# A change to a kernel

A Trainium2 kernel in Tile. Each change is traced through the code before it is run; then its result is given, and at the end why.

## The inputs

From the reference program:

~~~python
D_MODEL = 1024
BATCH = 1
SEQ = 512
DEPTH = 2
GRID_W = 64
CTX_LEN = 256
N_MOD = 9
D_FF = 2816
ALPHA = (2 * DEPTH) ** 0.25
BETA = (8 * DEPTH) ** -0.25
EPS = 1e-6
A_HEADS = 6
A_KV_HEADS = 2
HEAD_DIM = 64
ROPE_THETA = 10000.0
Q_BLOCK = 128
HY_WIDTH = 256
HY_EMB = 33
HY_BANDS = (HY_EMB - 1) // 2
HY_ORDER = 64
HY_TARGET = 1e-2
HY_FAST = 0.3
HY_SLOW = 1.5
C_HEADS = 6
C_Q_LORA = 256
C_KV_LORA = 128
C_NOPE = 64
C_ROPE = 32
C_V = 64
A_WIDTH = A_HEADS * HEAD_DIM
C_WIDTH = C_HEADS * C_V
D_MIX = A_WIDTH + HY_WIDTH + C_WIDTH
A_COLS = (A_HEADS + 2 * A_KV_HEADS) * HEAD_DIM
B_COLS = 3 * HY_WIDTH
C_COLS = C_Q_LORA + C_KV_LORA + C_ROPE
P_IN = A_COLS + B_COLS + C_COLS
kernel_name = "hybrid_parallel_gqa_hyena_mla_block"
~~~

The reference program's inputs, by name, type and shape:

~~~text
x: float32 [1, 512, 1024]
c: float32 [1, 1024]
ctx: float32 [1, 256, 1024]
c_ctx: float32 [1024]
ada_w: float32 [2, 1024, 9216]
ada_b: float32 [2, 9216]
ffn1_w_gu: float32 [2, 1024, 5632]
ffn1_w_down: float32 [2, 2816, 1024]
ffn2_w_gu: float32 [2, 1024, 5632]
ffn2_w_down: float32 [2, 2816, 1024]
ln_g: float32 [2, 3, 1024]
ln_b: float32 [2, 3, 1024]
w_in: float32 [2, 1024, 1824]
w_out: float32 [2, 1024, 1024]
a_q_norm: float32 [2, 64]
a_k_norm: float32 [2, 64]
hy_conv_w: float32 [2, 3, 768]
hy_conv_b: float32 [2, 768]
hy_f_w1: float32 [2, 33, 64]
hy_f_b1: float32 [2, 64]
hy_f_w2: float32 [2, 64, 64]
hy_f_b2: float32 [2, 64]
hy_f_w3: float32 [2, 64, 64]
hy_f_b3: float32 [2, 64]
hy_f_w4: float32 [2, 64, 512]
hy_f_freq: float32 [2, 64]
hy_bias: float32 [2, 256]
mla_q_norm: float32 [2, 256]
mla_kv_norm: float32 [2, 128]
mla_w_uq: float32 [2, 256, 576]
mla_w_ukv: float32 [2, 128, 768]
~~~

## The kernel

This version passes the check below. Parts that the changes do not touch are left out, as marked.

~~~python
import math
from contextlib import ExitStack
import numpy as np
import concourse.bass as bass
import concourse.tile as tile
from concourse import mybir
from concourse._compat import with_exitstack
from concourse.masks import make_identity
F32 = mybir.dt.float32
F32R = mybir.dt.float32r
I32 = mybir.dt.int32
AF = mybir.ActivationFunctionType
ALU = mybir.AluOpType
AX = mybir.AxisListType
PSUM = bass.MemoryType.PSUM
DRAM = bass.MemoryType.DRAM
L = 2
D = 1024
SEQ = 512
CTX = 256
NTOK = SEQ + CTX
NT = NTOK // 128
NLT = SEQ // 128
KT = D // 128
DFF = 2816
NF = DFF // 128
ALPHA = (2 * L) ** 0.25
EPS = 1e-6
PARTS = (6, 6, 4, 6)
MAGIC = 12582912.0
TWO_PI_1 = 6.28125
TWO_PI_2 = 0.0019350051879882812
TWO_PI_3 = 2.0 * math.pi - TWO_PI_1 - TWO_PI_2
U_BUFS = 18
W_BUFS = 12
RAW_BUFS = 3
TMP_BUFS = 4
class Core:
    def __init__(self, ctx, tc, a, out):
        self.tc, self.nc, self.a, self.out = tc, tc.nc, a, out
        pool = lambda name, bufs, **k: ctx.enter_context(tc.tile_pool(name=name, bufs=bufs, **k))
        self.cpool = pool("consts", 1)
        self.lpool = pool("layer", 1)
        self.hpool = pool("hid", 1)
        self.upool = pool("units", U_BUFS)
        self.wpool = pool("weights", W_BUFS)
        self.rpool = pool("raw", RAW_BUFS)
        self.tpool = pool("temps", TMP_BUFS)
        self.spool = pool("small", 8)
        self.dpool = pool("scratch", 1, space=DRAM)
        self.ppool = pool("psum", 4, space=PSUM)
        self.n = 0
        self.flip = 0
        nc = self.nc
        self.H = self.hpool.tile([128, KT, NTOK], F32R, tag="Hhi", name="Hhi")
        self.Hl = self.hpool.tile([128, KT, NTOK], F32R, tag="Hlo", name="Hlo")
        self.ident = self.const([128, 128], "ident")
        make_identity(nc, self.ident)
        self.ones = self.const([128, 128], "ones")
        nc.gpsimd.memset(self.ones, 1.0)
    def nm(self, s):
        self.n += 1
        return f"{s}_{self.n}"
    def const(self, shape, tag, dt=F32, pool=None):
        return (pool or self.cpool).tile(shape, dt, tag=tag, name=self.nm(tag))
    def unit(self, dt=F32):
        return self.upool.tile([128, 1024], dt, tag="u", name=self.nm("u"))
    def tmp(self):
        return self.tpool.tile([128, 1024], F32, tag="t", name=self.nm("t"))
    def small(self, n=32):
        return self.spool.tile([128, 32], F32, tag="s", name=self.nm("s"))[:, :n]
    def ps(self):
        return self.ppool.tile([128, 1024], F32, tag="p", name=self.nm("p"))
    def load(self, dst, src):
        self.nc.sync.dma_start(dst, src)
    def copy(self, out, in_):
        self.flip ^= 1
        if self.flip:
            self.nc.scalar.copy(out, in_)
        else:
            self.nc.vector.tensor_copy(out, in_)
    def weights(self, src, n, after=None):
        nc = self.nc
        raw = self.rpool.tile([128, 1024], F32, tag="r", name=self.nm("raw"))
        self.load(raw[:, :n], src)
        hi = self.wpool.tile([128, 1024], F32R, tag="w", name=self.nm("whi"))
        lo = self.wpool.tile([128, 1024], F32R, tag="w", name=self.nm("wlo"))
        if after is None:
            nc.scalar.copy(hi[:, :n], raw[:, :n])
        else:
            with self.tc.issue_after(after):
                nc.scalar.copy(hi[:, :n], raw[:, :n])
        nc.vector.tensor_tensor(lo[:, :n], raw[:, :n], hi[:, :n].bitcast(F32), ALU.subtract)
        return hi, lo
    def mm3(self, out, sh, sl, mh, ml, first, last):
        mm = self.nc.tensor.matmul
        mm(out, sh, mh, start=first, stop=False)
        mm(out, sh, ml, start=False, stop=False)
        return mm(out, sl, mh, start=False, stop=last)
    def split(self, hi, lo, src, scale=None):
        nc = self.nc
        if scale is None:
            nc.scalar.copy(hi, src)
            nc.vector.tensor_tensor(lo, src, hi.bitcast(F32), ALU.subtract)
        else:
            nc.scalar.activation(hi, src, AF.Copy, scale=scale)
            nc.vector.scalar_tensor_tensor(lo, src, scale, hi.bitcast(F32), ALU.mult, ALU.subtract)
    def rsqrt(self, y, v, t):
        ts, tt = self.nc.vector.tensor_scalar, self.nc.vector.tensor_tensor
        stt = self.nc.vector.scalar_tensor_tensor
        one = v.shape[-1] == 1
        def vyy(t):
            if one:
                stt(t, v, y, y, ALU.mult, ALU.mult)
            else:
                tt(t, v, y, ALU.mult)
                tt(t, t, y, ALU.mult)
# ... lines 118 to 132 left out
    def norm_stats(self, x):
        nc = self.nc
        st = self.small(24)
# ... lines 136 to 142 left out
        return r[:, 1:2], r[:, 3:4]
    def pre(self, l, j, x, kind, rescale=True):
        nc = self.nc
        rstd, nmr = self.norm_stats(x)
        hn = self.tmp()
        nc.scalar.activation(hn, x, AF.Identity, bias=nmr, scale=rstd)
        if rescale:
            nc.gpsimd.tensor_scalar(x, x, ALPHA, None, ALU.mult)
        p = self.ps()
        for k in range(KT):
            nc.tensor.transpose(p[:, 128 * k:128 * k + 128], hn[:, 128 * k:128 * k + 128], self.ident)
        h = self.tmp()
        i = 0 if j < NLT else 1
        sh, sc = self.mcol[l][kind], self.mcol[l][kind + 1]
        for k in range(KT):
            nc.scalar.activation(h[:, 128 * k:128 * k + 128], p[:, 128 * k:128 * k + 128], AF.Identity,
                                 bias=sh[:, k, i:i + 1], scale=sc[:, k, i:i + 1])
        h = h.rearrange("p (k t) -> p k t", k=KT)
        hi, lo = self.H[:, :, 128 * j:128 * j + 128], self.Hl[:, :, 128 * j:128 * j + 128]
        nc.scalar.copy(hi, h)
        nc.vector.tensor_tensor(lo, h, hi.bitcast(F32), ALU.subtract)
    def post(self, j, P, acc, c0, gate, gb):
        nc = self.nc
        t = self.tmp()
        n = D - c0
        nc.vector.tensor_tensor(t[:, :n], acc, gate[:, c0:], ALU.mult)
        nc.gpsimd.tensor_tensor(P[:, c0:], P[:, c0:], t[:, :n], ALU.add)
        rstd, nmr = self.norm_stats(P)
        nc.scalar.activation(P, P, AF.Identity, bias=nmr, scale=rstd)
        nc.gpsimd.tensor_tensor(P, P, gb[0], ALU.mult)
        nc.vector.tensor_tensor(P, P, gb[1], ALU.add)
    def gates(self, l, kind):
        g = []
        for i in range(2 if (l == 0 or kind == 2) else 1):
            t = self.unit()
            self.load(t, self.grow[l][kind][i].partition_broadcast(128))
            g.append(t)
        return g
    def gain(self, l, i):
        g, b = self.unit(), self.unit()
        self.load(g, self.a["ln_g"][l, i].partition_broadcast(128))
        self.load(b, self.a["ln_b"][l, i].partition_broadcast(128))
        return g, b
    def ada_setup(self):
        nc = self.nc
# ... lines 188 to 193 left out
        self.grow = [{k: self.dpool.tile([2, D], F32, tag=f"grow{l}{k}", name=f"grow{l}{k}") for k in (2, 5, 8)}
                     for l in range(L)]
    def ada(self, l, kind, big=False):
        nc = self.nc
        p = self.ps()
        for k in range(KT):
            w = self.unit() if big else self.rpool.tile([128, 1024], F32, tag="r", name=self.nm("adaw"))
            self.load(w, self.a["ada_w"][l, k, :, kind * D:(kind + 1) * D])
            for j in range(4):
                nc.tensor.matmul(p[32 * j:32 * j + 32, 0:256], self.cpad[:, k, :], w[:, 256 * j:256 * j + 256],
                                 start=k == 0, stop=k == KT - 1, tile_position=(0, 32 * j))
        m = self.tmp()
        self.load(m[:, 256:512], self.a["ada_b"][l, kind].unsqueeze(1).broadcast_to([4, 32, 256]))
        nc.vector.tensor_tensor(m[:, 0:256], p[:, 0:256], m[:, 256:512], ALU.add)
        if kind % 3 == 2:
            if kind != 5:
                nc.vector.tensor_scalar(m[:, 0:256], m[:, 0:256], 0.5, None, ALU.mult)
            for j in range(4):
                self.load(self.grow[l][kind][:, 256 * j:256 * j + 256], m[32 * j:32 * j + 2, 0:256])
            return
        q = self.ps()
        for h in range(2):
            nc.tensor.transpose(q[:, 128 * h:128 * h + 128], m[:, 128 * h:128 * h + 128], self.ident)
        src = q[:, 0:256].rearrange("p (h j r) -> p h j r", h=2, j=4)[:, :, :, 0:2]
        dst = self.mcol[l][kind].rearrange("p (j h) i -> p h j i", h=2)
        for h in range(2):
            nc.vector.tensor_scalar(dst[:, h], src[:, h], 1.0 if kind % 3 == 1 else 0.0, None, ALU.add)
    def ffn(self, l, s, ntok, P, fillers=()):
# ... lines 222 to 227 left out
        F = 0
        fillers = list(fillers)
        for pi, n in enumerate(PARTS):
            acts = []
            for f2 in range(0, n, 2):
                aLh, aLl = self.unit(F32R), self.unit(F32R)
                aC = None if lat_only else self.unit(F32R).rearrange("p (f s t) -> p f s t", f=2, s=2)
                wts, pc = [], None
                def lat(f):
                    gu = [self.weights(wgu[l, F + f2 + f, i], 1024) for i in range(2)]
                    wts.append(gu)
# ... lines 239 to 264 left out
            def stat(f, j):
                aLh, aLl, aC = acts[f // 2]
                if j < NLT:
                    c = 512 * (f % 2) + 128 * j
                    return aLh[:, c:c + 128], aLl[:, c:c + 128]
                c = 128 * (j - NLT)
                return aC[:, f % 2, 0, c:c + 128], aC[:, f % 2, 1, c:c + 128]
# ... lines 272 to 310 left out
            F += n
    def act(self, g, u, hi, lo, n):
        nc = self.nc
        t = self.tmp()[:, :n]
        nc.scalar.activation(t, g, AF.Silu)
        nc.vector.tensor_tensor(t, t, u, ALU.mult)
        nc.scalar.copy(hi, t)
        nc.gpsimd.tensor_tensor(lo, t, hi.bitcast(F32), ALU.subtract)
# ... lines 319 to 324 left out
        src, k = x[:33, :n], 33
# ... lines 326 to 384 left out
    def filter_setup(self):
# ... lines 386 to 392 left out
        for l, n in ((0, SEQ), (0, CTX), (1, SEQ)):
            self.spec[l, n] = self.dpool.tile([128, 2, 2 * n], F32, tag=f"spec{l}{n}", name=f"spec{l}{n}")
    def rms(self, ssq, n):
        w = ssq.shape[-1]
        v, y, t = self.small(w), self.small(w), self.small(w)
        self.nc.vector.tensor_scalar(v, ssq, 1.0 / n, EPS, ALU.mult, ALU.add)
        self.rsqrt(y, v, t)
        return y
    def head_norm(self, p, nh, dst):
        nc = self.nc
        sq = self.tmp()[:, :64 * nh]
        nc.scalar.activation(sq, p, AF.Square)
        ss = self.small(nh)
        nc.vector.tensor_reduce(ss, sq.rearrange("p (h d) -> p h d", h=nh), AX.X, ALU.add)
        r = self.rms(ss, 64)
        nc.vector.tensor_tensor(dst.rearrange("p (h d) -> p h d", h=nh), p.rearrange("p (h d) -> p h d", h=nh),
                                r.unsqueeze(2).broadcast_to([128, nh, 64]), ALU.mult)
    def rope(self, dst, src, nh, d, ct, st, t):
        gp = self.nc.gpsimd.tensor_tensor
        h2 = d // 2
        s = src.rearrange("p (h d) -> p h d", h=nh)
        tt = t.rearrange("p (h d) -> p h d", h=nh)
        bc = lambda x, n: x.unsqueeze(1).broadcast_to([128, nh, n])
        gp(tt[:, :, :h2], s[:, :, h2:], bc(st[:, :h2], h2), ALU.mult)
        gp(tt[:, :, h2:], s[:, :, :h2], bc(st[:, h2:], h2), ALU.mult)
        gp(s, s, bc(ct, d), ALU.mult)
        for x in dst:
            gp(x, s, tt, ALU.add)
# ... lines 421 to 432 left out
    def mix_setup(self):
        a = self.a
        self.ropeC = self.const([128, 2, NLT, 32], "ropeC")
        self.load(self.ropeC, a["ropeC"])
    def proj(self, l, name, nu, ku, n, toks, use):
        ws = [self.weights(self.a[name][l, i], ku * n) for i in range(nu)]
        for j in toks:
            p = self.ps()[:, :n]
            for k in range(KT):
                wh, wl = ws[k // ku]
                c = (k % ku) * n
                jj = slice(128 * j, 128 * j + 128)
                self.mm3(p, self.H[:, k, jj], self.Hl[:, k, jj], wh[:, c:c + n], wl[:, c:c + n], k == 0, k == KT - 1)
            use(j, p)
    def mix(self, l, need_ctx):
        nc, a, tc = self.nc, self.a, self.tc
        T = nc.tensor.transpose
        toks = range(NT)
        qtoks = range(NT if need_ctx else NLT)
        nq = len(qtoks)
        streams = ((0, NLT), (NLT, NT)) if need_ctx else ((0, NLT),)
        both = ((0, NLT), (NLT, NT))
        self.rope_tables(l)
        lc = lambda shape, tag, src: (lambda t: (self.load(t, src), t)[1])(self.const(shape, tag, pool=self.lpool))
        convw = lc([128, 6, 4], "convw", a["hy_conv"][l])
        dskip = lc([128, 2], "dskip", a["hy_bias"][l])
        mlag = lc([128, 3], "mlag", a["mla_g"][l])
        kL = [self.unit(F32R) for _ in range(2)]
        kC = self.unit(F32R)
        V = [self.unit() for _ in range(3)]
        Vj = lambda j, c0, c1: V[j // 2][:, 512 * (j % 2) + c0:512 * (j % 2) + c1]
        cT = [self.wpool.tile([128, 1024], F32R, tag="w", name=self.nm("ckv")) for _ in range(2)]
        kR = self.unit(F32R)
        kvt = {}
        def use_kv(j, p):
            t = self.unit()
            kvt[j] = t
            lat = j < NLT
            kn = self.tmp()
            self.head_norm(p[:, 0:128], 2, kn[:, 0:128])
            kd = t[:, 0:256].rearrange("p (h r d) -> p h r d", h=2, r=2)
            if lat:
                self.rope([kd[:, :, r] for r in range(2)], kn[:, 0:128], 2, 64, self.rtab[:, 2, j], self.rtab[:, 3, j],
                          kn[:, 128:256])
            else:
                for r in range(2):
                    nc.gpsimd.tensor_tensor(kd[:, :, r], kn[:, 0:128].rearrange("p (h d) -> p h d", h=2),
                                            self.qkg[:, 2].unsqueeze(1).broadcast_to([128, 2, 64]), ALU.mult)
            nc.scalar.copy(Vj(j, 0, 128), p[:, 128:256])
            ss = self.small(1)
            nc.scalar.activation(kn[:, 256:384], p[:, 256:384], AF.Square, accum_out=ss)
            r = self.rms(ss, 128)
            nc.scalar.activation(t[:, 256:384], p[:, 256:384], AF.Copy, scale=r)
            kr = t[:, 384:480].rearrange("p (r d) -> p r d", r=3)
            if lat:
                nc.scalar.copy(kn[:, 384:416], p[:, 384:416])
                self.rope([kr[:, r:r + 1] for r in range(3)], kn[:, 384:416], 1, 32, self.ropeC[:, 0, j],
                          self.ropeC[:, 1, j], kn[:, 416:448])
            else:
                nc.scalar.copy(kr, p[:, 384:416].unsqueeze(1).broadcast_to([128, 3, 32]))
# ... lines 493 to 527 left out
        QL = [self.unit(F32R) for _ in range(3)]
        QC = [self.unit(F32R) for _ in range(2)] if need_ctx else None
        qst = lambda QL, QC, h, j: (QL[h // 2][:, 512 * (h % 2) + 128 * j:512 * (h % 2) + 128 * j + 128] if j < NLT else
                                    QC[h // 4][:, 256 * (h % 4) + 128 * (j - NLT):256 * (h % 4) + 128 * (j - NLT) + 128])
        def stack(dst, p, odd):
            o = 64 * odd
            src, hi, lo = p[o:o + 64], dst[o:o + 64], dst[64 - o:128 - o]
            nc.scalar.copy(hi, src)
            nc.vector.tensor_tensor(lo, src, hi.bitcast(F32), ALU.subtract)
        for j0, j1 in streams:
            n = 128 * (j1 - j0)
            for hp in range(3):
                p = self.ps()[:, :n]
                for j in range(j0, j1):
                    T(p[:, 128 * (j - j0):128 * (j - j0) + 128], qtj(j)[:, 128 * hp:128 * hp + 128], self.ident)
                for r in range(2):
                    h = 2 * hp + r
                    dst = (QL[h // 2][:, 512 * (h % 2):512 * (h % 2) + 512] if j0 == 0 else
                           QC[h // 4][:, 256 * (h % 4):256 * (h % 4) + 256])
                    stack(dst, p, r)
        cqt = [self.unit() for _ in range((nq + 3) // 4)]
        cqj = lambda j: cqt[j // 4][:, 256 * (j % 4):256 * (j % 4) + 256]
        def use_cq(j, p):
            t, ss = self.tmp(), self.small(1)
            nc.scalar.activation(t[:, :256], p, AF.Square, accum_out=ss)
            r = self.rms(ss, 256)
            nc.scalar.activation(cqj(j), p, AF.Copy, scale=r)
        self.proj(l, "w_cq", 2, 4, 256, qtoks, use_cq)
        cqL = [self.wpool.tile([128, 1024], F32R, tag="w", name=self.nm("cqL")) for _ in range(2)]
        cqC = self.wpool.tile([128, 1024], F32R, tag="w", name=self.nm("cqC")) if need_ctx else None
        cqs = lambda k, j0, j1: ((cqL[0][:, 512 * k + 128 * j0:512 * k + 128 * j1],
                                  cqL[1][:, 512 * k + 128 * j0:512 * k + 128 * j1]) if j0 < NLT else
                                 (cqC[:, 256 * k + 128 * (j0 - NLT):256 * k + 128 * (j1 - NLT)],
                                  cqC[:, 512 + 256 * k + 128 * (j0 - NLT):512 + 256 * k + 128 * (j1 - NLT)]))
        for j0, j1 in streams:
            for k in range(2):
                p = self.ps()[:, :128 * (j1 - j0)]
                for j in range(j0, j1):
                    T(p[:, 128 * (j - j0):128 * (j - j0) + 128], cqj(j)[:, 128 * k:128 * k + 128], self.ident)
                hi, lo = cqs(k, j0, j1)
                self.split(hi, lo, p, mlag[:, k:k + 1])
        hyL = [self.unit() for _ in range(2)]
        hyC = self.unit() if need_ctx else None
        hys = lambda i, s: (hyL[i // 2][:, 512 * (i % 2):512 * (i % 2) + 512] if s == 0 else
                            hyC[:, 256 * i:256 * i + 256])
        for ch in range(2):
# ... lines 574 to 597 left out
        def score_a(S, h, j):
            q = qst(QL, QC, h, j)
            kv = h // 3
            for i in range(2):
                if j < NLT:
                    nc.tensor.matmul(S[:, 0:512], q, kL[i][:, 512 * kv:512 * kv + 512], start=i == 0, stop=i == 1)
                o = 512 if j < NLT else 0
                nc.tensor.matmul(S[:, o:o + 256], q, kC[:, 512 * i + 256 * kv:512 * i + 256 * kv + 256],
                                 start=i == 0, stop=i == 1)
        for hp in range(3):
# ... lines 608 to 613 left out
        for j in toks:
# ... lines 615 to 617 left out
            p = self.ps()[:, :384]
            self.mm3(p, st[0], st[1], uq2[0][:, 512:896], uq2[1][:, 512:896], True, True)
            nc.scalar.copy(Vj(j, 128, 512), p)
        CS = 96 ** -0.5
        qr = [self.unit() for _ in range((nq + 1) // 2)]
        qrj = lambda j: qr[j // 2][:, 512 * (j % 2):512 * (j % 2) + 192]
        for j in qtoks:
            p = self.ps()[:, :192]
            for i in range(2):
                for k in range(2):
                    hi, lo = cqs(k, j, j + 1)
                    nc.tensor.matmul(p, (hi, lo)[i].bitcast(F32), uqr[:, k], start=i + k == 0, stop=i + k == 2)
            if j < NLT:
                t = self.tmp()
                nc.scalar.mul(t[:, 0:192], p, CS)
                self.rope([qrj(j).rearrange("p (h d) -> p h d", h=6)], t[:, 0:192], 6, 32, self.ropeC[:, 0, j],
                          self.ropeC[:, 1, j], t[:, 192:384])
            else:
                nc.scalar.mul(qrj(j), p, CS)
        last = None
        for hp in range(3):
            QN, QR = self.unit(F32R), self.unit(F32R)
            QX = self.unit(F32R) if need_ctx else None
            KN = [self.unit(F32R) for _ in range(2)]
            KX = self.unit(F32R)
            for r in range(2):
                h = 2 * hp + r
                for s, (j0, j1) in enumerate(both):
                    n = 128 * (j1 - j0)
                    p = self.ps()[:, :n]
                    self.mm3(p, uk[0][:, 128 * h:128 * h + 128], uk[1][:, 128 * h:128 * h + 128],
                             cT[s][:, 0:n], cT[s][:, n:2 * n], True, True)
                    if s == 0:
                        self.split(KN[0][:, 512 * r:512 * r + 512], KN[1][:, 512 * r:512 * r + 512], p)
                    else:
                        self.split(KX[:, 256 * r:256 * r + 256], KX[:, 512 + 256 * r:768 + 256 * r], p)
                wq, o = (uq1, 256 * h) if h < 4 else (uq2, 256 * (h - 4))
                for s, (j0, j1) in enumerate(streams):
                    n = 128 * (j1 - j0)
                    p = self.ps()
                    for k in range(2):
                        c = o + 128 * k
                        hi, lo = cqs(k, j0, j1)
                        last = self.mm3(p[:, :n], wq[0][:, c:c + 128], wq[1][:, c:c + 128], hi, lo, k == 0, k == 1)
                    dst = QN[:, 512 * r:512 * r + 512] if s == 0 else QX[:, 256 * r:256 * r + 256]
                    nc.scalar.mul(dst, p[:, :n], CS)
                    nc.vector.scalar_tensor_tensor(dst[64:128], p[64:128, :n], CS, dst[64:128].bitcast(F32),
                                                   ALU.mult, ALU.subtract)
                    for j in range(j0, j1):
                        x = self.small(32)
                        c = 512 + 128 * (j - j0)
                        t3 = self.spool.tile([128, 96], F32, tag="q3", name=self.nm("q3"), bufs=4)
                        nc.gpsimd.tensor_copy(t3.rearrange("p (r d) -> p r d", r=3),
                                              qrj(j)[:, 32 * h:32 * h + 32].unsqueeze(1).broadcast_to([128, 3, 32]))
                        T(p[:96, c:c + 128], t3, self.ident)
                    dst = QR[:96, 512 * r:512 * r + 512] if s == 0 else QX[:96, 512 + 256 * r:768 + 256 * r]
                    nc.scalar.copy(dst, p[:96, 512:512 + n])
                    nc.vector.tensor_tensor(dst[32:64], p[32:64, 512:512 + n], dst[32:64].bitcast(F32), ALU.subtract)
            def score_c(S, h, j):
                r = h % 2
                if j < NLT:
# ... lines 679 to 684 left out
                for i in range(2):
                    if j < NLT:
                        nc.tensor.matmul(S[:, 0:512], qn, KN[i][:, 512 * r:512 * r + 512], start=i == 0, stop=False)
                    nc.tensor.matmul(S[:, o:o + 256], qn, KX[:, 512 * i + 256 * r:512 * i + 256 * r + 256],
                                     start=i == 0, stop=False)
                if j < NLT:
                    nc.tensor.matmul(S[:, 0:512], qr_, kR[:96, 0:512], start=False, stop=True)
                nc.tensor.matmul(S[:, o:o + 256], qr_, kR[:96, 512:768], start=False, stop=True)
            ev = self.attend(score_c, lambda h, j: Vj(j, 128 + 64 * h, 192 + 64 * h), 2 * hp, qtoks, 5 + hp)
            if hp == 1:
                self.after = ev
    def attend(self, score, vals, h0, qtoks, kt):
        nc = self.nc
        o = self.ps()
        for j in qtoks:
            keys = range(NT) if j < NLT else range(NLT, NT)
            n = 128 * len(keys)
            pts = []
            for r in range(2):
                S = self.ps()
                score(S, h0 + r, j)
                st = self.small(3)
                nc.vector.tensor_reduce(st[:, 0:1], S[:, :n], AX.X, ALU.max, negate=True)
                P = self.tmp()
                e = nc.scalar.activation(P[:, :n], S[:, :n], AF.Exp, bias=st[:, 0:1], accum_out=st[:, 1:2])
                nc.vector.reciprocal(st[:, 2:3], st[:, 1:2])
                nc.gpsimd.tensor_scalar(P[:, :n], P[:, :n], st[:, 2:3], None, ALU.mult)
                p = self.ps()
                for i in range(len(keys)):
                    nc.tensor.transpose(p[:, 128 * i:128 * i + 128], P[:, 128 * i:128 * i + 128], self.ident)
                PT = self.tmp()
                self.copy(PT[:, :n], p[:, :n])
                pts.append(PT)
            for i, k in enumerate(keys):
                for r in range(2):
                    nc.tensor.matmul(o[64 * r:64 * r + 64, 128 * j:128 * j + 128], vals(h0 + r, k),
                                     pts[r][:, 128 * i:128 * i + 128], start=i == 0, stop=i == len(keys) - 1,
                                     tile_position=(0, 64 * r))
        n = 128 * len(qtoks)
        self.split(self.H[:, kt, :n], self.Hl[:, kt, :n], o[:, :n])
        return e.ins
    def hyena(self, l, hys, dskip, streams):
        nc, a = self.nc, self.a
        for s, (j0, j1) in enumerate(streams):
            nt = j1 - j0
            n = 128 * nt
            uT = self.unit()
            p = self.ps()
            for j in range(nt):
                for c in range(2):
                    nc.tensor.transpose(p[:, 256 * j + 128 * c:256 * j + 128 * c + 128],
                                        hys(c, s)[:, 128 * j:128 * j + 128], self.ident)
            self.copy(uT[:, :256 * nt], p[:, :256 * nt])
            tb, U = [], []
            r = 1024 // n
            for i in range(2):
                us = []
                for q in range((nt * n + 1023) // 1024):
                    u = self.unit()
                    m = min(r, nt)
                    self.load(u.rearrange("p (m k) -> p m k", k=n)[:, :m],
                              a[f"hy_t{n}"][i, r * q:r * q + m].rearrange("m p k -> p m k"))
                    us.append(u)
                tb.append(us)
            at = lambda i, t, c, w: tb[i][(t * n + c) // 1024][:, (t * n + c) % 1024:(t * n + c) % 1024 + w]
            for i in range(2):
                p = self.ps()
                for k in range(nt):
                    for t in range(nt):
                        nc.tensor.matmul(p[:, 256 * k:256 * k + 256], at(i, t, 128 * k, 128),
                                         uT[:, 256 * t:256 * t + 256], start=t == 0, stop=t == nt - 1)
                U.append(p)
            w = 256 * nt
            G = self.unit(), self.unit()
            for i in range(2):
                self.load(G[i][:, :w], self.spec[l, n][:, i])
            Y = self.unit(), self.unit()
            t = self.tmp()
            tt = nc.vector.tensor_tensor
            tt(Y[0][:, :w], U[0][:, :w], G[0][:, :w], ALU.mult)
            tt(Y[1][:, :w], U[0][:, :w], G[1][:, :w], ALU.mult)
            tt(t[:, :w], U[1][:, :w], G[1][:, :w], ALU.mult)
            nc.gpsimd.tensor_tensor(Y[0][:, :w], Y[0][:, :w], t[:, :w], ALU.subtract)
            t = self.tmp()
            tt(t[:, :w], U[1][:, :w], G[0][:, :w], ALU.mult)
            nc.gpsimd.tensor_tensor(Y[1][:, :w], Y[1][:, :w], t[:, :w], ALU.add)
            for c in range(2):
                p = self.ps()[:, :n]
                for k in range(nt):
                    for i in range(2):
                        nc.tensor.matmul(p, Y[i][:, 256 * k + 128 * c:256 * k + 128 * c + 128], at(i, k, 0, n),
                                         start=k + i == 0, stop=k == nt - 1 and i == 1)
                y = self.tmp()[:, :n]
                nc.vector.scalar_tensor_tensor(y, hys(c, s), dskip[:, c:c + 1], p, ALU.mult, ALU.add)
                nc.gpsimd.tensor_tensor(y, y, hys(2 + c, s), ALU.mult)
                self.split(self.H[:, 3 + c, 128 * j0:128 * j1], self.Hl[:, 3 + c, 128 * j0:128 * j1], y)
    def mix_out(self, l, ntok):
# ... lines 782 to 785 left out
        P = [self.unit() for _ in range(ntok)]
        for j in range(ntok):
            self.load(P[j], self.xs[l][128 * j:128 * j + 128])
            nc.gpsimd.tensor_scalar(P[j], P[j], ALPHA, None, ALU.mult)
        acc = [self.ps() for _ in range(ntok // 2)]
        for kp in range(4):
            wh, wl = self.weights(w[l, kp, 0], 1024, after=self.after)
            for g in range(2):
                k = 2 * kp + g
                for j in range(ntok):
                    jj = slice(128 * j, 128 * j + 128)
                    self.mm3(acc[j // 2][:, 512 * (j % 2):512 * (j % 2) + 512], self.H[:, k, jj], self.Hl[:, k, jj],
                             wh[:, 512 * g:512 * g + 512], wl[:, 512 * g:512 * g + 512], k == 0, k == KT - 1)
        for q in range(ntok // 2):
            t = self.tmp()
            nc.vector.tensor_tensor(t.rearrange("p (j c) -> p j c", j=2), acc[q].rearrange("p (j c) -> p j c", j=2),
                                    gate[0 if 2 * q < NLT else 1][:, 0:512].unsqueeze(1).broadcast_to([128, 2, 512]),
                                    ALU.mult)
            for r in range(2):
                x = P[2 * q + r][:, 0:512]
                nc.gpsimd.tensor_tensor(x, x, t[:, 512 * r:512 * r + 512], ALU.add)
        ws = [self.weights(w[l, kp, 1], 1024, after=self.after) for kp in range(4)]
        for j in range(ntok):
            p = self.ps()[:, :512]
            jj = slice(128 * j, 128 * j + 128)
            for k in range(KT):
                wh, wl = ws[k // 2]
                c = 512 * (k % 2)
                self.mm3(p, self.H[:, k, jj], self.Hl[:, k, jj], wh[:, c:c + 512], wl[:, c:c + 512], k == 0, k == KT - 1)
            self.post(j, P[j], p, 512, gate[0 if j < NLT else 1], gb)
            yield j, P
    def run(self):
        nc = self.nc
        self.ada_setup()
        self.filter_setup()
        self.mix_setup()
        self.xs = [self.dpool.tile([NTOK, D], F32, tag=f"xs{l}", name=f"xs{l}") for l in range(L)]
        for k in (0, 1):
            self.ada(0, k, big=True)
        P = [self.unit() for _ in range(NT)]
        for j in range(NT):
            self.load(P[j], self.a["x_all"][128 * j:128 * j + 128])
            self.pre(0, j, P[j], 0)
        self.ada(0, 2)
        self.filters(0, SEQ, 0)
        self.filters(0, CTX, SEQ)
        self.filters(1, SEQ, 0)
        for l in range(L):
            last = l == L - 1
            fill = [lambda k=k: self.ada(l, k) for k in (3, 4, 5)]
            for j in self.ffn(l, 1, NT, P, fill):
                self.load(self.xs[l][128 * j:128 * j + 128], P[j])
                self.pre(l, j, P[j], 3, rescale=False)
            del P
            self.mix(l, not last)
            for k in (6, 7, 8):
                self.ada(l, k)
            n = NLT if last else NT
            for j, P in self.mix_out(l, n):
                self.pre(l, j, P[j], 6)
            fill = [lambda k=k: self.ada(l + 1, k) for k in (0, 1, 2)] if not last else []
            for j in self.ffn(l, 2, n, P, fill):
                if last:
                    self.load(self.out[128 * j:128 * j + 128], P[j])
                else:
                    self.pre(l + 1, j, P[j], 0)
@with_exitstack
def backbone_kernel(ctx: ExitStack, tc: tile.TileContext, a, out):
    Core(ctx, tc, a, out).run()
def _tables():
    f = np.float32
    def rope(rot):
        rows = SEQ // 64
        row = np.repeat(np.arange(rows, dtype=f), 64)
        col = np.tile(np.arange(64, dtype=f), rows)
        nf = rot // 4
        inv = (f(10000.0) ** (-np.arange(nf, dtype=f) / f(nf))).astype(f)
        ang = np.concatenate([row[:, None] * inv, col[:, None] * inv], -1).astype(f)
        c, s = np.cos(ang).astype(f), np.sin(ang).astype(f)
        t = np.stack([np.concatenate([c, c], -1), np.concatenate([-s, s], -1)])
        return np.ascontiguousarray(t.reshape(2, NLT, 128, rot).transpose(2, 0, 1, 3))
    out = {"ropeA": rope(64), "ropeC": rope(32)}
    z, dec = [], []
    deltas = np.abs(np.linspace(math.log(1e-2) / 1.5, math.log(1e-2) / 0.3, 256, dtype=f))
    for n in (SEQ, CTX):
        t = np.linspace(0.0, 1.0, n, dtype=f)[:, None]
        w = (f(2.0 * math.pi) * np.arange(n, dtype=f)[:, None] / f(n)).astype(f)
        fr = np.linspace(1e-4, 15, 16, dtype=f)[None, :]
        z.append(np.concatenate([t, np.cos(fr * w), -np.sin(fr * w)], -1).astype(f).T)
        dec.append(np.exp(-t * deltas).astype(f).reshape(n // 128, 128, 256))
        k = np.arange(n, dtype=np.float64)
        a1 = np.pi * np.outer(2 * k + 1, 2 * k + 1) / (4 * n)
        a2 = np.pi * np.outer(k, 2 * k + 1) / (2 * n)
        for name, ang in ((f"hy_t{n}", a1), (f"hy_ft{n}", a2)):
            out[name] = np.stack([np.cos(ang), np.sin(ang)]).astype(f).reshape(2, n // 128, 128, n)
    out["hy_z"] = np.concatenate(z, 1)
    out["hy_decay"] = np.concatenate(dec, 0)
    return out
def kernel(**inputs):
# ... lines 885 to 926 left out
    aps = {k: nc.dram_tensor(f"in_{k}", v.shape, mybir.dt.from_np(v.dtype), kind="ExternalInput").ap()
           for k, v in arr.items()}
    out = nc.dram_tensor("out_x", (SEQ, D), F32, kind="ExternalOutput").ap()
# ... lines 930 to 934 left out
~~~

## The check

Each version is built for the chip and then run in the instruction-level simulator with its race detector on. The run must end, and the outputs must be finite and agree with the reference within bounds. A version can fail by a data race, a semaphore race, a deadlock, NaN or inf, wrong values, a read of memory that it has not written, or a refusal by the build. The simulator fills memory that was never written with NaN and refuses most reads of bytes that still belong to an earlier tile. Tile gives a tile its slot at its first write; tiles of one tag take their slots in the order in which the code first writes them, while other ready work may be reordered; a deadlock over slots is found when the kernel is built. The race detector takes semaphore waits and drains, with what follows from them, as order. Queue order serves between TensorE's matmuls and transposes, except in the row-tile case below; on another engine it does not order a compute instruction's write after an earlier compute instruction's read, whatever the distance. It also counts as data races, when nothing orders them, two engines on one PSUM bank and 32-partition quadrant, reads included; two matmuls from different row tiles of one tiling mode into one bank and quadrant; and two Pool instructions in which different Q7 cores both read or both write the same 16 partitions, the cores being counted from each operand's start partition. A wait on an engine's compute instruction covers its earlier compute instructions. Most reads of SBUF or PSUM bytes last written under another tensor's name are refused, padding included.

## Change 1, to the kernel above

~~~diff
--- before.py
+++ after.py
@@ -1,3 +1,4 @@
+import heapq
 import math
 from contextlib import ExitStack
 import numpy as np
@@ -35,9 +36,223 @@
 W_BUFS = 12
 RAW_BUFS = 3
 TMP_BUFS = 4
+S_BUFS = 12
+class Recorder:
+    WRITES = ("out", "accum_out")
+    LAT = {"same": 130.0, "cross": 180.0, "dma": 2000.0}
+    def __init__(self, nc):
+        self.nc = nc
+        self.ops = []
+        self.touch = {}
+        self.pools = {}
+        for e in ("tensor", "vector", "scalar", "gpsimd", "sync"):
+            setattr(self, e, _Engine(self, e))
+    def tile(self, pool, shape, dt, tag, name, bufs):
+        t = pool.tile(shape, dt, tag=tag, name=name, bufs=bufs)
+        ap = t[:]
+        self.pools[ap.tensor.name] = (pool.name if hasattr(pool, "name") else id(pool), tag, bufs)
+        return t
+    @staticmethod
+    def region(x):
+        name, pat, off = x.tensor.name, list(x.ap), x.offset
+        if x.space == DRAM:
+            g, quads, rows = 1024, 1, pat
+        else:
+            row = 1
+            for d in x.tensor.shape[1:]:
+                row *= d
+            p0, off = divmod(off, row)
+            g = 512 if x.space == PSUM else 16
+            quads, rows = 0, pat[1:]
+            for q in range(p0 // 32, (p0 + pat[0][1] - 1) // 32 + 1):
+                quads |= 1 << q
+            if x.space == PSUM:
+                quads = 15
+        runs = [off]
+        tail = 1
+        for st, n in sorted((tuple(r) for r in rows), key=lambda r: -abs(r[0])):
+            if st == tail or st <= g and n > 1:
+                tail = max(tail, st * (n - 1) + tail) if st != tail else st * n
+            else:
+                runs = [r + st * i for r in runs for i in range(n if st else 1)]
+        bits = 0
+        for r in runs:
+            a, b = r // g, (r + tail - 1) // g
+            bits |= ((1 << (b - a + 1)) - 1) << a
+        return name, bits, quads
+    def record(self, eng, method, args, kw):
+        reads, writes = [], []
+        for i, x in enumerate(args):
+            if isinstance(x, bass.AP):
+                (writes if i == 0 else reads).append(x)
+        for k, x in kw.items():
+            if isinstance(x, bass.AP):
+                (writes if k in self.WRITES else reads).append(x)
+        if method == "matmul" and not kw.get("start"):
+            reads.append(writes[0])
+        n = len(self.ops)
+        deps = set()
+        tiles = set()
+        for acc, wr in ((reads, False), (writes, True)):
+            for x in acc:
+                name, bits, quads = self.region(x)
+                if x.space == DRAM and str(name).startswith("in_"):
+                    continue
+                tiles.add(name)
+                log = self.touch.setdefault(name, [])
+                keep = []
+                for e in log:
+                    m, w, b, q = e
+                    if (wr or w) and b & bits and q & quads and m != n:
+                        deps.add(m)
+                    if wr and w | True and (b & ~bits) == 0 and (q & ~quads) == 0 and m != n:
+                        continue
+                    keep.append(e)
+                keep.append((n, wr, bits, quads))
+                self.touch[name] = keep
+        self.ops.append((eng, method, args, kw, deps, tiles, self.cost(eng, method, args, kw)))
+    @staticmethod
+    def cost(eng, method, args, kw):
+        out = args[0]
+        n = 1
+        for d in out.shape[1:]:
+            n *= d
+        if eng == "sync":
+            b = 4 * n * out.shape[0]
+            return 60.0 + b / 340.0
+        if eng == "tensor":
+            if method == "transpose":
+                return 110.0
+            f = 4.0 if args[1].dtype == F32 else 1.0
+            if f == 4.0 and args[1].shape[-1] <= 64:
+                f *= args[1].shape[-1] / 128.0
+            if f == 1.0 and n < 256:
+                f = 4.0
+            return 3.0 + f * n / 2.4
+        ins = [x for x in args[1:] if isinstance(x, bass.AP)]
+        psum = any(x.space == PSUM for x in ins)
+        for x in ins:
+            m = 1
+            for d in x.shape[1:]:
+                m *= d
+            n = max(n, m)
+        if eng == "scalar":
+            small = sum(isinstance(kw.get(k), bass.AP) for k in ("bias", "scale", "accum_out"))
+            return (90.0 if not psum else 52.0) + 93.0 * small + 0.833 * n
+        if eng == "gpsimd":
+            return 150.0 + (3.5 if method == "tensor_scalar" else 1.0 if method == "tensor_copy" else 2.2) * n
+        if method == "reciprocal":
+            return 65.0 + 6.3 * n
+        fast = method in ("tensor_scalar", "tensor_copy", "memset") and not psum
+        return 68.0 + (0.52 if fast else 1.04) * n
+    def order(self):
+        ops = self.ops
+        N = len(ops)
+        succ = [[] for _ in range(N)]
+        need = [0] * N
+        for n, op in enumerate(ops):
+            need[n] = len(op[4])
+            for m in op[4]:
+                succ[m].append(n)
+        left, first = {}, {}
+        queue = {}
+        for n, op in enumerate(ops):
+            for t in op[5]:
+                left[t] = left.get(t, 0) + 1
+                if t not in first:
+                    first[t] = n
+                    if t in self.pools:
+                        queue.setdefault(self.pools[t], []).append(t)
+        opens = [[] for _ in range(N)]
+        turn, free, freed = {}, {}, {}
+        for tag, ts in queue.items():
+            if len(ts) > tag[2]:
+                turn[tag] = 0
+                free[tag] = [0.0] * tag[2]
+                for t in ts:
+                    opens[first[t]].append((tag, t))
+        rank = {t: i for ts in queue.values() for i, t in enumerate(ts)}
+        ends = {}
+        ready = [0.0] * N
+        when = {e: 0.0 for e in ("tensor", "vector", "scalar", "gpsimd", "sync")}
+        future = {e: [] for e in when}
+        avail = {e: [] for e in when}
+        parked = {}
+        res = []
+        def offer(n):
+            t0 = ready[n]
+            for tag, t in opens[n]:
+                if turn[tag] != rank[t] or not free[tag]:
+                    parked.setdefault(tag, []).append(n)
+                    return
+                t0 = max(t0, free[tag][0])
+            heapq.heappush(future[ops[n][0]], (t0, n))
+        for n in range(N):
+            if not need[n]:
+                offer(n)
+        while len(res) < N:
+            best = None
+            for e in when:
+                while future[e] and future[e][0][0] <= when[e]:
+                    heapq.heappush(avail[e], heapq.heappop(future[e])[1])
+                if avail[e]:
+                    t0 = when[e]
+                elif future[e]:
+                    t0 = future[e][0][0]
+                else:
+                    continue
+                if best is None or t0 < best[0]:
+                    best = (t0, e)
+            t0, e = best
+            while future[e] and future[e][0][0] <= t0:
+                heapq.heappush(avail[e], heapq.heappop(future[e])[1])
+            n = heapq.heappop(avail[e])
+            lost = [tag for tag, t in opens[n] if turn[tag] != rank[t] or not free[tag] or free[tag][0] > t0]
+            if lost:
+                offer(n)
+                if not any(n in v for v in parked.values()) and all(free[tag][0] <= t0 for tag, _ in opens[n]):
+                    raise AssertionError("slot")
+                continue
+            wake = []
+            for tag, t in opens[n]:
+                heapq.heappop(free[tag])
+                turn[tag] += 1
+                wake.append(tag)
+            res.append(n)
+            end = t0 + ops[n][6]
+            when[e] = end
+            done = end + (self.LAT["dma"] if e == "sync" else 0.0)
+            for m in succ[n]:
+                lat = 0.0 if e == "tensor" == ops[m][0] else self.LAT["same" if e == ops[m][0] else "cross"]
+                ready[m] = max(ready[m], done + lat)
+                need[m] -= 1
+                if not need[m]:
+                    offer(m)
+            for t in ops[n][5]:
+                left[t] -= 1
+                ends[t] = max(ends.get(t, 0.0), done)
+                if not left[t] and t in self.pools and self.pools[t] in free:
+                    tag = self.pools[t]
+                    heapq.heappush(free[tag], ends[t] + self.LAT["cross"])
+                    wake.append(tag)
+            for tag in wake:
+                for m in parked.pop(tag, ()):
+                    offer(m)
+        self.end = max(when.values())
+        return res
+    def issue(self):
+        for n in self.order():
+            eng, method, args, kw = self.ops[n][:4]
+            getattr(getattr(self.nc, eng), method)(*args, **kw)
+class _Engine:
+    def __init__(self, rec, eng):
+        self._rec, self._eng = rec, eng
+    def __getattr__(self, method):
+        return lambda *a, **k: self._rec.record(self._eng, method, a, k)
 class Core:
     def __init__(self, ctx, tc, a, out):
-        self.tc, self.nc, self.a, self.out = tc, tc.nc, a, out
+        self.tc, self.a, self.out = tc, a, out
+        self.nc = Recorder(tc.nc)
         pool = lambda name, bufs, **k: ctx.enter_context(tc.tile_pool(name=name, bufs=bufs, **k))
         self.cpool = pool("consts", 1)
         self.lpool = pool("layer", 1)
@@ -46,31 +261,30 @@
         self.wpool = pool("weights", W_BUFS)
         self.rpool = pool("raw", RAW_BUFS)
         self.tpool = pool("temps", TMP_BUFS)
-        self.spool = pool("small", 8)
+        self.spool = pool("small", S_BUFS)
         self.dpool = pool("scratch", 1, space=DRAM)
         self.ppool = pool("psum", 4, space=PSUM)
         self.n = 0
         self.flip = 0
-        nc = self.nc
         self.H = self.hpool.tile([128, KT, NTOK], F32R, tag="Hhi", name="Hhi")
         self.Hl = self.hpool.tile([128, KT, NTOK], F32R, tag="Hlo", name="Hlo")
         self.ident = self.const([128, 128], "ident")
-        make_identity(nc, self.ident)
+        make_identity(tc.nc, self.ident)
         self.ones = self.const([128, 128], "ones")
-        nc.gpsimd.memset(self.ones, 1.0)
+        tc.nc.gpsimd.memset(self.ones, 1.0)
     def nm(self, s):
         self.n += 1
         return f"{s}_{self.n}"
     def const(self, shape, tag, dt=F32, pool=None):
-        return (pool or self.cpool).tile(shape, dt, tag=tag, name=self.nm(tag))
+        return self.nc.tile(pool or self.cpool, shape, dt, tag, self.nm(tag), 1)
     def unit(self, dt=F32):
-        return self.upool.tile([128, 1024], dt, tag="u", name=self.nm("u"))
+        return self.nc.tile(self.upool, [128, 1024], dt, "u", self.nm("u"), U_BUFS)
     def tmp(self):
-        return self.tpool.tile([128, 1024], F32, tag="t", name=self.nm("t"))
+        return self.nc.tile(self.tpool, [128, 1024], F32, "t", self.nm("t"), TMP_BUFS)
     def small(self, n=32):
-        return self.spool.tile([128, 32], F32, tag="s", name=self.nm("s"))[:, :n]
+        return self.nc.tile(self.spool, [128, 32], F32, "s", self.nm("s"), S_BUFS)[:, :n]
     def ps(self):
-        return self.ppool.tile([128, 1024], F32, tag="p", name=self.nm("p"))
+        return self.nc.tile(self.ppool, [128, 1024], F32, "p", self.nm("p"), 4)
     def load(self, dst, src):
         self.nc.sync.dma_start(dst, src)
     def copy(self, out, in_):
@@ -79,24 +293,20 @@
             self.nc.scalar.copy(out, in_)
         else:
             self.nc.vector.tensor_copy(out, in_)
-    def weights(self, src, n, after=None):
-        nc = self.nc
-        raw = self.rpool.tile([128, 1024], F32, tag="r", name=self.nm("raw"))
+    def weights(self, src, n):
+        nc = self.nc
+        raw = self.nc.tile(self.rpool, [128, 1024], F32, "r", self.nm("raw"), RAW_BUFS)
         self.load(raw[:, :n], src)
-        hi = self.wpool.tile([128, 1024], F32R, tag="w", name=self.nm("whi"))
-        lo = self.wpool.tile([128, 1024], F32R, tag="w", name=self.nm("wlo"))
-        if after is None:
-            nc.scalar.copy(hi[:, :n], raw[:, :n])
-        else:
-            with self.tc.issue_after(after):
-                nc.scalar.copy(hi[:, :n], raw[:, :n])
+        hi = self.nc.tile(self.wpool, [128, 1024], F32R, "w", self.nm("whi"), W_BUFS)
+        lo = self.nc.tile(self.wpool, [128, 1024], F32R, "w", self.nm("wlo"), W_BUFS)
+        nc.scalar.copy(hi[:, :n], raw[:, :n])
         nc.vector.tensor_tensor(lo[:, :n], raw[:, :n], hi[:, :n].bitcast(F32), ALU.subtract)
         return hi, lo
     def mm3(self, out, sh, sl, mh, ml, first, last):
         mm = self.nc.tensor.matmul
         mm(out, sh, mh, start=first, stop=False)
         mm(out, sh, ml, start=False, stop=False)
-        return mm(out, sl, mh, start=False, stop=last)
+        mm(out, sl, mh, start=False, stop=last)
     def split(self, hi, lo, src, scale=None):
         nc = self.nc
         if scale is None:
@@ -197,7 +407,7 @@
         nc = self.nc
         p = self.ps()
         for k in range(KT):
-            w = self.unit() if big else self.rpool.tile([128, 1024], F32, tag="r", name=self.nm("adaw"))
+            w = self.unit() if big else self.nc.tile(self.rpool, [128, 1024], F32, "r", self.nm("adaw"), RAW_BUFS)
             self.load(w, self.a["ada_w"][l, k, :, kind * D:(kind + 1) * D])
             for j in range(4):
                 nc.tensor.matmul(p[32 * j:32 * j + 32, 0:256], self.cpad[:, k, :], w[:, 256 * j:256 * j + 256],
@@ -461,7 +671,7 @@
         kC = self.unit(F32R)
         V = [self.unit() for _ in range(3)]
         Vj = lambda j, c0, c1: V[j // 2][:, 512 * (j % 2) + c0:512 * (j % 2) + c1]
-        cT = [self.wpool.tile([128, 1024], F32R, tag="w", name=self.nm("ckv")) for _ in range(2)]
+        cT = [self.nc.tile(self.wpool, [128, 1024], F32R, "w", self.nm("ckv"), W_BUFS) for _ in range(2)]
         kR = self.unit(F32R)
         kvt = {}
         def use_kv(j, p):
@@ -553,8 +763,8 @@
             r = self.rms(ss, 256)
             nc.scalar.activation(cqj(j), p, AF.Copy, scale=r)
         self.proj(l, "w_cq", 2, 4, 256, qtoks, use_cq)
-        cqL = [self.wpool.tile([128, 1024], F32R, tag="w", name=self.nm("cqL")) for _ in range(2)]
-        cqC = self.wpool.tile([128, 1024], F32R, tag="w", name=self.nm("cqC")) if need_ctx else None
+        cqL = [self.nc.tile(self.wpool, [128, 1024], F32R, "w", self.nm("cqL"), W_BUFS) for _ in range(2)]
+        cqC = self.nc.tile(self.wpool, [128, 1024], F32R, "w", self.nm("cqC"), W_BUFS) if need_ctx else None
         cqs = lambda k, j0, j1: ((cqL[0][:, 512 * k + 128 * j0:512 * k + 128 * j1],
                                   cqL[1][:, 512 * k + 128 * j0:512 * k + 128 * j1]) if j0 < NLT else
                                  (cqC[:, 256 * k + 128 * (j0 - NLT):256 * k + 128 * (j1 - NLT)],
@@ -634,7 +844,6 @@
                           self.ropeC[:, 1, j], t[:, 192:384])
             else:
                 nc.scalar.mul(qrj(j), p, CS)
-        last = None
         for hp in range(3):
             QN, QR = self.unit(F32R), self.unit(F32R)
             QX = self.unit(F32R) if need_ctx else None
@@ -658,15 +867,14 @@
                     for k in range(2):
                         c = o + 128 * k
                         hi, lo = cqs(k, j0, j1)
-                        last = self.mm3(p[:, :n], wq[0][:, c:c + 128], wq[1][:, c:c + 128], hi, lo, k == 0, k == 1)
+                        self.mm3(p[:, :n], wq[0][:, c:c + 128], wq[1][:, c:c + 128], hi, lo, k == 0, k == 1)
                     dst = QN[:, 512 * r:512 * r + 512] if s == 0 else QX[:, 256 * r:256 * r + 256]
                     nc.scalar.mul(dst, p[:, :n], CS)
                     nc.vector.scalar_tensor_tensor(dst[64:128], p[64:128, :n], CS, dst[64:128].bitcast(F32),
                                                    ALU.mult, ALU.subtract)
                     for j in range(j0, j1):
-                        x = self.small(32)
                         c = 512 + 128 * (j - j0)
-                        t3 = self.spool.tile([128, 96], F32, tag="q3", name=self.nm("q3"), bufs=4)
+                        t3 = self.nc.tile(self.spool, [128, 96], F32, "q3", self.nm("q3"), 4)
                         nc.gpsimd.tensor_copy(t3.rearrange("p (r d) -> p r d", r=3),
                                               qrj(j)[:, 32 * h:32 * h + 32].unsqueeze(1).broadcast_to([128, 3, 32]))
                         T(p[:96, c:c + 128], t3, self.ident)
@@ -690,9 +898,7 @@
                 if j < NLT:
                     nc.tensor.matmul(S[:, 0:512], qr_, kR[:96, 0:512], start=False, stop=True)
                 nc.tensor.matmul(S[:, o:o + 256], qr_, kR[:96, 512:768], start=False, stop=True)
-            ev = self.attend(score_c, lambda h, j: Vj(j, 128 + 64 * h, 192 + 64 * h), 2 * hp, qtoks, 5 + hp)
-            if hp == 1:
-                self.after = ev
+            self.attend(score_c, lambda h, j: Vj(j, 128 + 64 * h, 192 + 64 * h), 2 * hp, qtoks, 5 + hp)
     def attend(self, score, vals, h0, qtoks, kt):
         nc = self.nc
         o = self.ps()
@@ -706,7 +912,7 @@
                 st = self.small(3)
                 nc.vector.tensor_reduce(st[:, 0:1], S[:, :n], AX.X, ALU.max, negate=True)
                 P = self.tmp()
-                e = nc.scalar.activation(P[:, :n], S[:, :n], AF.Exp, bias=st[:, 0:1], accum_out=st[:, 1:2])
+                nc.scalar.activation(P[:, :n], S[:, :n], AF.Exp, bias=st[:, 0:1], accum_out=st[:, 1:2])
                 nc.vector.reciprocal(st[:, 2:3], st[:, 1:2])
                 nc.gpsimd.tensor_scalar(P[:, :n], P[:, :n], st[:, 2:3], None, ALU.mult)
                 p = self.ps()
@@ -722,7 +928,6 @@
                                      tile_position=(0, 64 * r))
         n = 128 * len(qtoks)
         self.split(self.H[:, kt, :n], self.Hl[:, kt, :n], o[:, :n])
-        return e.ins
     def hyena(self, l, hys, dskip, streams):
         nc, a = self.nc, self.a
         for s, (j0, j1) in enumerate(streams):
@@ -789,7 +994,7 @@
             nc.gpsimd.tensor_scalar(P[j], P[j], ALPHA, None, ALU.mult)
         acc = [self.ps() for _ in range(ntok // 2)]
         for kp in range(4):
-            wh, wl = self.weights(w[l, kp, 0], 1024, after=self.after)
+            wh, wl = self.weights(w[l, kp, 0], 1024)
             for g in range(2):
                 k = 2 * kp + g
                 for j in range(ntok):
@@ -804,7 +1009,7 @@
             for r in range(2):
                 x = P[2 * q + r][:, 0:512]
                 nc.gpsimd.tensor_tensor(x, x, t[:, 512 * r:512 * r + 512], ALU.add)
-        ws = [self.weights(w[l, kp, 1], 1024, after=self.after) for kp in range(4)]
+        ws = [self.weights(w[l, kp, 1], 1024) for kp in range(4)]
         for j in range(ntok):
             p = self.ps()[:, :512]
             jj = slice(128 * j, 128 * j + 128)
@@ -851,7 +1056,10 @@
                     self.pre(l + 1, j, P[j], 0)
 @with_exitstack
 def backbone_kernel(ctx: ExitStack, tc: tile.TileContext, a, out):
-    Core(ctx, tc, a, out).run()
+    core = Core(ctx, tc, a, out)
+    core.run()
+    with tc.manual_schedule():
+        core.nc.issue()
 def _tables():
     f = np.float32
     def rope(rot):
~~~

### Trace

1. Hunks in order.
   - `import heapq` and `S_BUFS = 12` are added.
   - `Recorder` and `_Engine` log every engine call with regions, dependencies and a cost. `order()` list-schedules the log and `issue()` replays it.
   - `Core.nc` becomes a Recorder. `make_identity` and the `ones` memset stay on `tc.nc`.
   - The allocators (tags u, t, s, p, r, w, q3, consts) go through `Recorder.tile`. Tag s grows from 8 to 12 slots of 128 bytes.
   - `weights` loses `after` and its `issue_after`; `mm3`, `attend` and `mix` lose their returned handles.
   - The unwritten `x = self.small(32)` goes.
   - `backbone_kernel` calls `core.nc.issue()` inside `tc.manual_schedule()`.

2. Space: tag s grows by 4 × 128 = 512 bytes per partition. PSUM stays at four [128, 1024] F32 tiles, which is 4 × 4 KiB = 16 KiB, all eight banks. No fifth PSUM tile can be live.

3. Region arithmetic. Can `region` miss an overlap?
   - For rows [[512,2],[1,512]], step 512 is above g = 16, so two runs are made; step 1 equals tail, so tail becomes 512.
   - For an inner step of 2 (the `mcol` destination) the tail becomes 2(n-1)+1, an over-estimate.
   - A step of 0 adds nothing to the span.
   - A DRAM `xs` row block [[1024,128],[1,1024]] gives a tail of 130049 + 1023 = 131072, all of it.
   - `bits |= ((1 << (b - a + 1)) - 1) << a` rounds outward. The cover is conservative.

4. Log pruning: `if wr and w | True and (b & ~bits) == 0 ...: continue` drops an entry covered by a new write. Is an order lost? The line above has already run `deps.add(m)` for that entry, because a write conflicts with everything it overlaps, so later accesses inherit the order through the new write. `accum_out` is in `WRITES`, and pointer scalars in `args` or `kw` count as reads. Data order survives.

5. PSUM accumulation groups: may two groups in one bank be interleaved wrongly? For PSUM, g = 512 elements is one bank and `quads = 15`, so any two writes to one bank of one tile are ordered as recorded. The flags therefore meet the same history. The Trainium skill (PSUM page) says that `first_mm` clears only the bank holding the output, so different banks do not disturb each other. This holds.

6. Removed `issue_after`: it carried an ordering edge for the `hi` copies in `mix_out`. The data dependencies raw → hi → lo are recorded by region, so nothing depends on the edge for values.

7. Slots in `order()`. A tile is gated only at one op: `first[t] = n` at its first recorded toucher, and `opens[first[t]].append((tag, t))`. `offer` tests `turn[tag] != rank[t] or not free[tag]` only over `opens[n]`. Question: can another op touch the tile before that one issues? It can, if it does not depend on the opener. Dependencies come only from `b & bits and q & quads`.

8. Take `attend` with `score_a`, j = 0..3. `S = self.ps()` is [128, 1024].
   - The first op is the matmul into `S[:, 0:512]`: offset 0, bits 0b01.
   - The second is `S[:, o:o + 256]` with o = 512: run 512, a = 512 // 512 = 1, b = 767 // 512 = 1, bits 0b10.
   - `0b01 & 0b10` is 0, so the second op takes no dependency on the opener. Its deps are the writers of `q` and `kC` only, and `opens` for it is empty.

   So the bank-1 matmuls of each S (i = 0, then i = 1) go to `future["tensor"]` as soon as q and kC are done, whatever the slot state.

9. Run it by hand. QL and kC are complete before these scores.
   - j = 0, r = 0: the opener of S0 takes a slot and bank 1 follows. The reduce over n = 768 costs 68 + 1.04·768 ≈ 867 ns, and the Exp 52 + 186 + 640 ≈ 878 ns.
   - Meanwhile the S tile for r = 1 and the S tiles of j = 1, 2, 3 (two each) have openers held: first-touch order puts S0, p0, S1, p1, then o, then the next S, and `turn` must equal `rank`. Those openers are appended to `parked`.
   - Their bank-1 matmuls are not parked. Each costs 3 + 256/2.4 ≈ 110 ns and is popped when the tensor queue has no lower-numbered ready op. Within the roughly 1.7 µs of reduce and Exp about fifteen fit, which is the pairs of seven tiles.

   The issue list thus has first writes to more than four tag p tiles, none of them finished.

10. Does any line delay such an op? `lost` again looks only at `opens[n]`. The `free` bookkeeping never sees the early write. `left[t]` decreases, but a tile is released only at zero, and its reduce still needs the parked bank-0 matmuls. No printed line closes this.

11. The same shape appears elsewhere. In `pre`, transposes k = 4..7 write bank 1 and do not depend on k = 0, so with PSUM full k = 4 issues while k = 0 is parked. In `use_kv`, `kn[:, 256:384]` is written by Square with no edge from `kn[:, 0:128]`, so a tmp tile can be touched ahead of its gate.

12. What follows at issue? Replay runs under `tc.manual_schedule()`, and Tile gives a slot at first write. With four slots, the fifth live tile's first write needs a release. Each S tile written early is released only after its reduce and Exp, which need its bank-0 matmuls, and these stand later in the issue list on the same tensor queue. The tensor instruction waits for a slot whose release waits for instructions behind it. That is a cycle over slots, found at build.

13. Remaining places. Could the model itself get stuck? The lowest unissued op has its turn, and its slot frees by earlier ops as long as the recorded order fits, so the heap does not starve by itself. Parts of `ffn`, `lat` and `score_c` are left out and are not judged. Whether a tile handle counts as `bass.AP` is not printed either.

14. Weighing. Regions, pruning and accumulation order hold, so wrong values or races are unlikely to be met first. The slot gate covers only one toucher, while bank-disjoint matmuls bypass it in every score loop. The expected failure is a deadlock over PSUM slots when the recorded order is issued. The remaining doubt is how `manual_schedule` treats an order that overruns its slots.

Verdict before the run: it deadlocks (chance of passing: 17 in 100).

### Result

The version deadlocked.

~~~text
DeadlockException: Deadlock detected!
Tile p_110_211 (needed by I-4037, InstMatmult from kernel.py::246) is waiting for a slot of tag 'p' of pool 'psum' (bufs=4); all of that tag's slots are held by p_105_206, p_198_299, p_206_307, p_208_309.
If the tiles on a line above must be live at the same time, raise bufs= for their tag or give some of them another tag.
  line 1138, in kernel: with tile.TileContext(nc) as tc:
~~~

## Trying a fix

Steps 7 and 12 found it. Opener I-4037 of `p_110_211` finds tag `p`'s four slots held by `p_105_206`, `p_198_299`, `p_206_307` and `p_208_309`; the last three likely bypassed `opens`. A repair can place every toucher behind its tile's opener, for all tiles in `self.pools`.

~~~diff
--- before.py
+++ after.py
@@ -164,4 +164,8 @@
                     if t in self.pools:
                         queue.setdefault(self.pools[t], []).append(t)
+                elif t in self.pools and first[t] not in op[4]:
+                    op[4].add(first[t])
+                    need[n] += 1
+                    succ[first[t]].append(n)
         opens = [[] for _ in range(N)]
         turn, free, freed = {}, {}, {}
~~~

No toucher can issue before its opener, and an opener needs its turn and a slot whose former tile has issued all its accesses, so the replay keeps at most four `p` tiles live. The edges run from lower to higher op numbers, so no cycle arises, and no space is added. The remaining risks are a recorded order that overfills a tag in a left-out part, leaving `best` as None, and a race that the deadlock hid. Chance of passing: 80 in 100.

The patched version passed the check.

The pass confirms the missing edge to the opener; the patched version was not run on a chip. The patch cures the fault. It gives up placing a bank- or quadrant-disjoint access before the opener, and counts that op's full modelled latency even where a tag has slots enough, as for most constants. That the last three holders bypassed `opens` was a guess at left-out lines. No other printed place needs mending.

## Why change 1 failed

The rule comes from the check's text: a tile gets its slot at its first write, and tiles of one tag are first written in code order. A list issued under `manual_schedule` has to supply an order of first writes that the slots can serve. Before the change, the engine calls went straight to Tile, which kept the order of first writes while moving other ready work.

On a chip. The build stops while the instructions are being ordered, so no program exists and nothing reaches a chip.

The trace in hindsight. The trace's forecast was right. Steps 7, 8, 10 and 12 decided it and hold. The site in steps 8 and 9 is likely not the reported one: `lat` alone, if called for all 22 f, names 132 weight tiles before `mix`, so the reported tiles likely predate attention. The mechanism of step 11's `pre` occurs earlier; the reported site likely lies in left-out lines.

Step 3, "an inner step of 2 (the `mcol` destination)": with the two columns that i likely has, j steps 4 and i steps 1. Step 14, "in every score loop", is too wide: in `score_a`, tokens with j >= NLT use o = 0, one bank, so nothing bypasses there. The result settles step 14's doubt: `manual_schedule` does not rescue an order that overruns its slots.

To carry over. When a hand-written scheduler gates a tile's slot at a single op, check that every other op touching that tile depends on it, including writes to disjoint banks or columns.
